# A change to a kernel

A Trainium2 kernel in Tile for eight cores. Each change is traced through the code before it is run; then its result is given, and at the end why.

## The inputs

From the reference program:

~~~python
D_MODEL = 2048
BATCH = 1
SEQ = 256
DEPTH = 2
N_META = 16
D_MIX = 2 * D_MODEL
EPS = 1e-6
POOL_WIDTH = D_MIX // 4
POOL_WINDOWS = (2, 4, 8, 16)
POOL_GROUP = POOL_WIDTH // 4
SSD_WIDTH = D_MIX // 2
SSD_HEADDIM = 64
SSD_HEADS = SSD_WIDTH // SSD_HEADDIM
SSD_GROUPS = 4
SSD_STATE = 128
SSD_CONV = 4
SSD_CHUNK = 128
SSD_CONV_DIM = SSD_WIDTH + 2 * SSD_GROUPS * SSD_STATE
ATTN_WIDTH = D_MIX // 4
ATTN_HEADDIM = 128
ATTN_HEADS = ATTN_WIDTH // ATTN_HEADDIM
ATTN_KV_HEADS = 2
IDX_HEADS = 16
IDX_HEADDIM = 64
INDEX_TOPK = 256
Q_BLOCK = 128
ROPE_THETA = 500000.0
ROPE_FRACTION = 4
SPLIT_SIZES = (POOL_WIDTH, POOL_WIDTH,
               SSD_WIDTH, SSD_CONV_DIM, SSD_HEADS,
               ATTN_HEADS * ATTN_HEADDIM,
               ATTN_KV_HEADS * ATTN_HEADDIM,
               ATTN_KV_HEADS * ATTN_HEADDIM,
               ATTN_WIDTH,
               IDX_HEADS * IDX_HEADDIM, IDX_HEADDIM, IDX_HEADS)
D_IN = sum(SPLIT_SIZES)
def setup_float32(seed: int = 0) -> dict:
    key = jax.random.key(0)
    ks = jax.random.split(key, 14)
    f = jnp.float32
    x = jax.random.normal(ks[0], (BATCH, SEQ, D_MODEL), f)
    meta_tokens = jax.random.normal(ks[1], (N_META, D_MODEL), f)
    pre_norm_w = 1.0 + 0.1 * jax.random.normal(ks[2], (DEPTH, D_MODEL), f)
    post_norm_w = 1.0 + 0.1 * jax.random.normal(ks[3], (DEPTH, D_MODEL), f)
    w_in = jax.random.normal(ks[4], (DEPTH, D_MODEL, D_IN), f) * D_MODEL ** -0.5
    pool_w = jax.random.normal(ks[5], (DEPTH, len(POOL_WINDOWS), POOL_GROUP, POOL_GROUP), f) * POOL_GROUP ** -0.5
    pool_scale = 1.0 + 0.1 * jax.random.normal(ks[6], (DEPTH, POOL_WIDTH), f)
    conv_w = jax.random.normal(ks[7], (DEPTH, SSD_CONV, SSD_CONV_DIM), f) * SSD_CONV ** -0.5
    conv_b = 0.01 * jax.random.normal(ks[8], (DEPTH, SSD_CONV_DIM), f)
    dt0 = jnp.exp(jax.random.uniform(ks[9], (DEPTH, SSD_HEADS), f)
                  * (math.log(0.1) - math.log(0.001)) + math.log(0.001))
    dt_bias = dt0 + jnp.log(-jnp.expm1(-dt0))
    a_log = jnp.log(jax.random.uniform(ks[10], (DEPTH, SSD_HEADS), f, minval=1.0, maxval=16.0))
    d_skip = 1.0 + 0.1 * jax.random.normal(ks[11], (DEPTH, SSD_HEADS), f)
    ssd_norm_w = 1.0 + 0.1 * jax.random.normal(ks[12], (DEPTH, SSD_WIDTH), f)
    w_out = jax.random.normal(ks[13], (DEPTH, D_MIX, D_MODEL), f) * D_MIX ** -0.5
    return {'x': x, 'meta_tokens': meta_tokens, 'pre_norm_w': pre_norm_w, 'post_norm_w': post_norm_w,
            'w_in': w_in, 'pool_w': pool_w, 'pool_scale': pool_scale, 'conv_w': conv_w, 'conv_b': conv_b,
            'dt_bias': dt_bias, 'a_log': a_log, 'd_skip': d_skip, 'ssd_norm_w': ssd_norm_w, 'w_out': w_out}
def setup_float32(seed=0):
    import zlib
    import numpy as np
    out = dict(_drawn_inputs(seed))
    spreads = {}
    factors = {'conv_b': 4.119}
    for name, (base, spread) in spreads.items():
        noise = np.random.default_rng([zlib.crc32(name.encode()), seed]).standard_normal(out[name].shape)
        drawn = base * np.exp(spread * noise) if base else spread * noise
        out[name] = __import__('jax').numpy.asarray(drawn.astype(out[name].dtype))
    for name, factor in factors.items():
        out[name] = (out[name] * factor).astype(out[name].dtype)
    return out
def setup_inputs():
    return {k: jnp.asarray(v).astype(jnp.bfloat16) for k, v in setup_float32(0).items()}
~~~

## The kernel

This version passes the check below. Parts that the changes do not touch are left out, as marked.

~~~python
import math
import numpy as np
import ml_dtypes
from concourse import mybir, bass
BF = mybir.dt.bfloat16
F32 = mybir.dt.float32
AF = mybir.ActivationFunctionType
OP = mybir.AluOpType
AX = mybir.AxisListType
G8 = [list(range(8))]
T = 272
TT = [(0, 128), (128, 128), (256, 16)]
D = 2048
NK = 16
# ... lines 15 to 27 left out
def _consts():
    t = np.arange(T)
    ident = np.eye(128, dtype=np.float32)
    ones = np.ones((128, 128), np.float32)
    pq = np.zeros((128, 128), np.float32)
# ... lines 33 to 35 left out
    pi = np.zeros((128, 128), np.float32)
# ... lines 37 to 40 left out
    dk = np.zeros((128, 128), np.float32)
    pk = np.zeros((128, 128), np.float32)
    for i in range(64):
        dk[i, i] = dk[i, 64 + i] = 1.0
    pk[:64, :64] = pi[:64, :64]
    pk[:64, 64:] = pi[:64, :64]
    delta = np.zeros((128, 34), np.float32)
# ... lines 48 to 50 left out
    U = _pad_rows((t[:, None] <= t[None, :]).astype(np.float32)).reshape(128, -1)
    TRI = _pad_rows((t[:, None] > t[None, :]).astype(np.float32)).reshape(128, -1)
# ... lines 53 to 57 left out
    cb = np.concatenate([ones, pq, pi, dk, pk, delta, U, TRI, gm], axis=1)
# ... lines 59 to 64 left out
    def rope(rot, d, reps):
        half = rot // 2
        inv = np.power(np.float32(500000.0), -(np.arange(half, dtype=np.float32) * 2.0 / rot)).astype(np.float32)
        ang = t.astype(np.float32)[None, :] * inv[:, None]
        c = np.ones((d, T), np.float32)
        s = np.zeros((d, T), np.float32)
        c[:half] = np.cos(ang)
        c[half:rot] = np.cos(ang)
        s[:half] = np.sin(ang)
        s[half:rot] = np.sin(ang)
        return np.tile(c, (reps, 1)), np.tile(s, (reps, 1))
    cq, sq = rope(32, 128, 1)
# ... lines 77 to 96 left out
def kernel(tc, ins, outs):
# ... lines 98 to 108 left out
    vp = nc.vector.partition_id()
    gp = nc.gpsimd.partition_id()
    import contextlib
    es = contextlib.ExitStack()
    with es:
# ... lines 114 to 120 left out
        def ps_mm(shape, dt=F32, name="pmm"):
            return psA.tile(shape, dt, name=name, tag="mm")
        def ps_ix(shape, dt=F32, name="pix"):
            return psI.tile(shape, dt, name=name, tag="ix")
        def ps_cv(shape, dt=F32, name="pcv"):
            return psC.tile(shape, dt, name=name, tag="cv")
        def ps_at(shape, dt=F32, name="pat"):
            return psT.tile(shape, dt, name=name, tag="at")
        act_last = [None]
        def aord(i):
            if act_last[0] is not None:
                tc.add_manual_dep(i.ins, act_last[0].ins.name,
                                  mybir.DependencyInfo(mybir.DependencyClass.NoSync, mybir.DependencyReason.DATA), reason="actset")
            act_last[0] = i
            return i
        def lnexp_set():
            aord(nc.scalar.preload_act_table_set("natural_log_exp_and_others"))
# ... lines 138 to 158 left out
        cb = cpool.tile([128, cb_np.shape[1]], BF, name="cb")
        def C(n, w=None):
            o, k = off[n]
            return cb[:, o:o + (w or k)]
        ident, ones, identf = idt[:], C("ones"), idtf[:]
# ... lines 164 to 168 left out
        W = [{}, {}]
# ... lines 170 to 181 left out
        def load_small(l):
            t = wpool.tile([128, NK, 128], BF, name=f"w{l}_small", tag="w_small")
            W[l]["small"] = t
            nc.vector.memset(t[:, :, 64:128], 0.0)
            for (dst, src, n) in ((0, 8224 + (qd // 2) * 256 + kvh * 128 + (qd % 2) * 64, 64),
                                  (64, 7168 + sp * 4, 4), (96, 10784 + sp * 8, 8), (104, 10848 + sp * 2, 2)):
                wdma(t[:, :, dst:dst + n], WIN[l][:, :, bass.ds(src, n)], depth=8 if l == 0 else 2)
        P = [{}, {}]
        def load_params(l):
# ... lines 191 to 196 left out
            for i, nm in enumerate(("a_log", "dt_bias", "d_skip")):
                q.dma_start(out=ab[:, 4 * i:4 * i + 4], in_=ins[nm][l:l + 1, bass.ds(gp * 4, 4)].broadcast_to([128, 4]))
# ... lines 199 to 202 left out
            for i, src in enumerate((gp * 256, gp * 256 + 128, bcsrc)):
                q.dma_start(out=pr[32 + 4 * i:36 + 4 * i, :], in_=ins["conv_w"][l][:, bass.ds(src, 128)])
            q.dma_start(out=pr[44:46, :], in_=ins["conv_b"][l, bass.ds(gp * 256, 256)].rearrange("(m p) -> m p", p=128))
            q.dma_start(out=pr[46:47, :], in_=ins["conv_b"][l:l + 1, bass.ds(bcsrc, 128)])
            q.dma_start(out=pr[47:48, :], in_=ins["pool_scale"][l:l + 1, bass.ds(gp * 128, 128)])
            q.dma_start(out=pr[48:50, :], in_=ins["ssd_norm_w"][l, bass.ds(gp * 256, 256)].rearrange("(m p) -> m p", p=128))
        def prep_params(l):
            d = P[l]
            pt = ps_cv([128, 50], BF, name="ppar")
            nc.tensor.transpose(pt[:], d["rows"][:], ident[:50, :50])
            c = cpool.tile([128, 52], F32, name=f"p{l}_cols")
            nc.vector.tensor_copy(c[:, 0:50], pt[:])
            for i in range(2):
                for hh in range(2):
                    nc.vector.tensor_copy(c[hh * 64:hh * 64 + 64, 50 + i:51 + i], d["ab"][hh * 64:hh * 64 + 64, 8 + 2 * i + hh:9 + 2 * i + hh])
            d["prew"], d["postw"] = c[:, 0:16], c[:, 16:32]
            d["cw"] = [[c[:, 32 + 4 * i + k:33 + 4 * i + k] for k in range(4)] + [c[:, 44 + i:45 + i]] for i in range(3)]
            d["sc"] = [c[:, 47 + i:48 + i] for i in range(5)]
            dg = cpool.tile([128, 3, 4, 128], BF, name=f"diag{l}", tag="diag")
            for i in (2, 0, 1):
                for k in range(4):
                    nc.gpsimd.tensor_scalar(out=dg[:, i, k, :], in0=ident, scalar1=d["cw"][i][k], scalar2=None, op0=OP.mult)
            d["diag"] = dg
        def load_rest(l):
            t = wpool.tile([128, 2, 128], BF, name=f"w{l}_pw")
            nc.sync.dma_start(out=t[:], in_=ins["pool_w"][l].rearrange("g c d -> (g c) d")[bass.ds(grp * 256, 256), bass.ds(par * 128, 128)].rearrange("(k p) d -> p k d", p=128))
            W[l]["pw"] = t
            t = wpool.tile([128, 4, D], BF, name=f"w{l}_out", tag=f"w_out{l}")
            W[l]["out"] = t
            wdma(t[:, 0, :], w_out[l][bass.ds(sp * 128, 128), :], depth=3 if l == 0 else 2)
            wdma(t[:, 1, :], w_out[l][bass.ds(sp * 256 + 1024, 128), :], depth=3 if l == 0 else 2)
            wdma(t[:, 2, :], w_out[l][bass.ds(sp * 256 + 1152, 128), :], depth=3 if l == 0 else 2)
            wdma(t[:, 3, :], w_out[l][bass.ds(sp * 128 + 3072, 128), :], depth=3 if l == 0 else 2)
# ... lines 236 to 238 left out
        for l in range(2):
            load_small(l)
            load_params(l)
            load_w(l, "iq", [(0, sp * 128 + 9760, 128)], 128)
            if l == 0:
                wdma(cf[:], cf_d[:, :])
                wdma(cb[:], cb_d[:, :])
            load_w(l, "bc", [(0, par * 512 + grp * 128 + 6144, 128)], 128)
            load_w(l, "pv", [(0, sp * 128, 128)], 128)
            if l == 0:
                wdma(pcb[:], pcb_d[bass.ds(sp * 128, 128), :])
                wdma(pcf[:], pcf_d[bass.ds(sp * 128, 128), :])
            load_w(l, "x", [(0, sp * 256 + 4096, 256)], 256)
            load_w(l, "aq", [(0, sp * 128 + 7200, 128)], 128)
            load_w(l, "z", [(0, sp * 256 + 2048, 256)], 256)
            load_w(l, "pg", [(0, sp * 128 + 1024, 128)], 128)
# ... lines 255 to 260 stand in the diff
        nc.vector.tensor_copy(prewf[:], ppw[:])
        uT = xpool.tile([128, NK, T], BF, name="uT", tag="u")
        ss0 = xpool.tile([128, 3], F32, name="ss0")
        rs0 = xpool.tile([128, 3], F32, name="rs0")
        junk = xpool.tile([128, D], BF, name="junk")
        for m in range(NK):
            pt = ps_mm([128, T], BF, name="ptx")
            for i, (t0, n) in enumerate(TT):
                nc.tensor.transpose(pt[:, t0:t0 + n], xt[i][:n, m * 128:(m + 1) * 128], ident[:n, :n])
            nc.vector.tensor_scalar(out=uT[:, m, :], in0=pt[:], scalar1=prewf[:, m:m + 1], scalar2=None, op0=OP.mult)
        for i, (t0, n) in enumerate(TT):
            aord(nc.scalar.activation(junk[:n, :], xt[i][:n, :], AF.Square, accum_out=ss0[:n, i:i + 1]))
        for i, (t0, n) in enumerate(TT):
            aord(nc.scalar.activation(rs0[:n, i:i + 1], ss0[:n, i:i + 1], AF.Ln, bias=epst[:n], scale=1.0 / D))
            aord(nc.scalar.activation(rs0[:n, i:i + 1], rs0[:n, i:i + 1], AF.Exp, scale=-0.5))
        rsr = xpool.tile([128, 8, 34], F32, name="rsr0", tag="rsr")
        prr = ps_cv([128, T], name="prr")
        for i, (t0, n) in enumerate(TT):
            dr = xpool.tile([128, 128], F32, name=f"dr{i}")
            nc.vector.tensor_scalar(out=dr[:n, :n], in0=identf[:n, :n], scalar1=rs0[:n, i:i + 1], scalar2=None, op0=OP.mult)
            nc.tensor.matmul(prr[:, t0:t0 + n], lhsT=onesf[:n, :], rhs=dr[:n, :n], start=True, stop=True)
        nc.vector.tensor_copy(rsr[:].rearrange("p r f -> p (r f)"), prr[:])
        hT = cpool.tile([128, NK, 34], F32, name="hT")
        def own_residual():
            for hf in range(2):
                ph = ps_cv([128, 8, 34], name="ph")
                for m8 in range(8):
                    m = hf * 8 + m8
                    for i, (t0, n) in enumerate(TT):
# ... lines 290 to 296 stand in the diff
                urhs = lambda k: u_all[k // 8][:, :, (k % 8) * 34:(k % 8 + 1) * 34]
# ... lines 298 to 353 stand in the diff
            dtr = wt([128, 3, 4], F32, "dtr")
            nc.vector.tensor_tensor(out=dtr[:], in0=pdt[:], in1=p["ab"][:, 4:8].unsqueeze(1).broadcast_to([128, 3, 4]), op=OP.add)
            dab = wt([128, 3, 4], F32, "dab")
            aord(nc.scalar.activation(dab[:], dtr[:], AF.Abs))
            aord(nc.scalar.activation(dab[:], dab[:], AF.Exp, scale=-1.0))
            aord(nc.scalar.activation(dab[:], dab[:], AF.Ln, bias=1.0))
            dt = wt([128, 3, 4], F32, "dt")
            nc.vector.scalar_tensor_tensor(out=dt[:], in0=dtr[:], scalar=0.0, in1=dab[:], op0=OP.max, op1=OP.add)
            Aex = wt([128, 4], F32, "Aex")
# ... lines 363 to 372 stand in the diff
                    nc.vector.tensor_scalar(out=lh[:n, i, 0:w], in0=TRI[:n, i, 0:w], scalar1=da[:n, i, h:h + 1], scalar2=None, op0=OP.mult)
                pd = ps_cv([128, 432], name="pd")
# ... lines 375 to 379 left out
                nc.tensor.matmul(pd[:16, 416:432], lhsT=lh[:16, 2, 256:272], rhs=U[:16, 2, 256:272], start=True, stop=True)
                E = wt([128, 432], BF, f"E{h}")
# ... lines 382 to 397 stand in the diff
                    m = nr * 34
                    pr = ps_ix([128, T], name="pr")
                    nc.tensor.matmul(pr[:m, :], lhsT=qi_r[h2 * 64:(h2 + 1) * 64, r0:r0 + nr, :].rearrange("p r f -> p (r f)"), rhs=ki2[h2 * 64:(h2 + 1) * 64, :], start=True, stop=True)
                    rw = wt([128, T], BF, f"rw{h2}{c}")
                    if (h2 + c) % 2:
# ... lines 403 to 411 stand in the diff
            work = [wt([34, T], F32, f"work{i}") for i in range(2)]
            nc.vector.tensor_tensor(out=work[0][:], in0=psc[:], in1=pcf[:34, :T], op=OP.add)
# ... lines 414 to 418 left out
            selb = wt([34, T], F32, "selb")
            nc.vector.tensor_scalar(out=selb[:], in0=work[0][:], scalar1=-2.0e38, scalar2=NEG, op0=OP.is_gt, op1=OP.mult)
# ... lines 421 to 479 stand in the diff
            gps = ps_cv([128, 432], name="gps")
            nc.tensor.matmul(gps[:, 0:272], lhsT=Bt[:, 0:128], rhs=Ct, start=True, stop=True)
# ... lines 482 to 484 left out
            nc.vector.tensor_tensor(out=gmk[:, 0:416], in0=gps[:, 0:416], in1=C("gm")[:, 0:416], op=OP.mult)
            nc.vector.tensor_tensor(out=gmk[:16, 416:432], in0=gps[:16, 416:432], in1=C("gm")[:16, 416:432], op=OP.mult)
            Ms = []
            for h in range(4):
                M = wt([128, 432], BF, f"M{h}")
# ... lines 490 to 536 stand in the diff
                pyd = ps_cv([128, T], name="pyd")
                for hh in range(2):
# ... lines 539 to 541 left out
                    c0 = h * 64
                    nc.tensor.matmul(o, lhsT=xdt[:, 0, c0:c0 + 64], rhs=M[:, 0:272], start=True, stop=False)
                    nc.tensor.matmul(o[:, 128:272], lhsT=xdt[:, 1, c0:c0 + 64], rhs=M[:, 272:416], start=False, stop=False)
                    nc.tensor.matmul(o[:, 256:272], lhsT=xdt[:16, 2, c0:c0 + 64], rhs=M[:16, 416:432], start=False, stop=True)
# ... lines 546 to 551 stand in the diff
            ssr = wt([1, T], F32, "ssr")
            nc.vector.tensor_copy(ssr[:], pss[:])
            ss_all = wt([8, T], F32, "ss_all")
            with tc.collective(replica_groups=G8, shared_outs=[ss_all[:]], sems=1, stream="b") as cc:
# ... lines 556 to 561 stand in the diff
            aord(nc.scalar.activation(rsg[:], prs[:], AF.Ln, bias=epst[:], scale=1.0 / 512))
            aord(nc.scalar.activation(rsg[:], rsg[:], AF.Exp, scale=-0.5))
            for i in range(2):
# ... lines 565 to 573 stand in the diff
                    nc.tensor.matmul(pl[:qn, k0:k0 + kn], lhsT=maskT[:kn, kt, q0:q0 + qn], rhs=ident[:kn, :kn], start=False, stop=kt == qt)
                st = wt([128, 4], F32, f"st{qt}")
                nc.vector.tensor_reduce(out=st[:qn, 0:1], in_=pl[:qn, :kend], axis=AX.X, op=OP.max)
                nc.vector.tensor_scalar(out=st[:qn, 1:2], in0=st[:qn, 0:1], scalar1=-scale, scalar2=None, op0=OP.mult)
                Pt = wt([128, T], BF, f"Pt{qt}")
# ... lines 579 to 589 stand in the diff
            nc.vector.tensor_tensor(out=mix[:, 3, :], in0=po[:], in1=ags[:], op=OP.mult)
            osb_t = wt([128, 4, 8, 136], BF, "osb_t")
# ... lines 592 to 597 stand in the diff
                    po_ = ps_mm([128, T], name="pout")
                    for k in range(4):
                        nc.tensor.matmul(po_[:], lhsT=Wl["out"][:, k, m * 128:(m + 1) * 128], rhs=mix[:, k, :], start=k == 0, stop=k == 3)
                    dst = osb_t[:, pc, :, m4 * 34:(m4 + 1) * 34]
                    src = po_[:].rearrange("p (s f) -> p s f", s=8)
                    if m % 2:
                        nc.scalar.copy(dst, src)
                    else:
                        nc.vector.tensor_copy(dst, src)
                with tc.collective(replica_groups=G8, shared_outs=[orv[pc][:]], sems=1, stream="ab"[pc % 2]) as cc:
# ... lines 608 to 620 stand in the diff
                    nc.tensor.matmul(pq_[:], lhsT=ones, rhs=sqt[:, m // 4, (m % 4) * 34:(m % 4 + 1) * 34], start=m == 0, stop=m == 15)
                aord(nc.scalar.activation(r, pq_[:], AF.Ln, bias=epst[:], scale=1.0 / D))
                aord(nc.scalar.activation(r, r, AF.Exp, scale=-0.5))
            r1 = wt([128, 34], F32, "r1")
            token_rs(sq, r1[:])
            def post_add(dst, m0, nm):
                nc.vector.tensor_tensor(out=t1[:, m0:m0 + nm, :], in0=t1[:, m0:m0 + nm, :], in1=r1[:].unsqueeze(1).broadcast_to([128, nm, 34]), op=OP.mult)
                nc.vector.tensor_tensor(out=dst, in0=hT[:, m0:m0 + nm, :], in1=t1[:, m0:m0 + nm, :], op=OP.add)
            if l == 0:
                prep_params(1)
                ub = wt([128, 2, 8, 34], BF, "ub")
                sq2 = wt([128, 4, 136], BF, "sq2")
                u_all = [xpool.tile([128, 8, 272], BF, name=f"u_all{i}", tag=("junk", "u")[i]) for i in range(2)]
# ... lines 634 to 639 stand in the diff
                        inc = cc.remote_dma_broadcast_einops(u_all[h][:], ub[:, h].rearrange("p m f -> p (m f)"), remote_sem=rc, repeat="R p f -> S p R f")
# ... lines 641 to 646 stand in the diff
                    inc = cc.remote_dma_broadcast_einops(rsr[:], r2[:], remote_sem=rc, repeat="R p f -> S p R f")
                    cc.wait_inc(rc, inc, acquire=[rsr[:]])
            else:
# ... lines 650 to 653 left out
                for a in range(4):
                    post_add(hb[:, a * 4:a * 4 + 4, :], a * 4, 4)
                    pf = ps_ix([34, 512], BF, name="pf")
                    for b in range(4):
                        nc.tensor.transpose(pf[:, b * 128:(b + 1) * 128], hb[:, a * 4 + b, :], ident)
                    ot = wt([34, 512], BF, f"ot{a}")
                    nc.scalar.copy(ot[:], pf[:])
                    with tc.collective(replica_groups=G8, shared_outs=[oq[a]], sems=1, stream="ab"[a % 2]) as cc:
                        (rc,) = cc.sems
                        inc = cc.remote_dma_broadcast_einops(oq[a], ot[:], remote_sem=rc, repeat="R p f -> S p R f")
                        cc.wait_inc(rc, inc, acquire=[oq[a]])
# ... lines 665 to 667 left out
~~~

## The check

Each version is built for the chip and then run in the instruction-level simulator with its race detector on. The run must end, and the outputs must be finite and agree with the reference within bounds. A version can fail by a data race, a semaphore race, a deadlock, NaN or inf, wrong values, a read of memory that it has not written, or a refusal by the build. The simulator fills memory that was never written with NaN and refuses most reads of bytes that still belong to an earlier tile. Tile gives a tile its slot at its first write; tiles of one tag take their slots in the order in which the code first writes them, while other ready work may be reordered; a deadlock over slots is found when the kernel is built. The race detector takes semaphore waits and drains, with what follows from them, as order. Queue order serves between TensorE's matmuls and transposes, except in the row-tile case below; on another engine it does not order a compute instruction's write after an earlier compute instruction's read, whatever the distance. It also counts as data races, when nothing orders them, two engines on one PSUM bank and 32-partition quadrant, reads included; two matmuls from different row tiles of one tiling mode into one bank and quadrant; and two Pool instructions in which different Q7 cores both read or both write the same 16 partitions, the cores being counted from each operand's start partition. A wait on an engine's compute instruction covers its earlier compute instructions. Most reads of SBUF or PSUM bytes last written under another tensor's name are refused, padding included.

## Change 1, to the kernel above

~~~diff
--- before.py
+++ after.py
@@ -255,6 +255,7 @@
             load_w(l, "ag", [(0, sp * 128 + 8736, 128)], 128)
             load_rest(l)
         Cq, Sq, Ci, Si = (cf[:, i * T:(i + 1) * T] for i in range(4))
+        es.enter_context(tc.manual_schedule(engines={mybir.EngineType.PE}))
         prewf = cpool.tile([128, NK], F32, name="prewf")
         ppw = ps_cv([128, 16], BF, name="ppw")
         nc.tensor.transpose(ppw[:], pw0[:], ident[:16, :16])
@@ -290,7 +291,32 @@
                         nc.tensor.matmul(ph[:, m8, :], lhsT=xt[i][:n, m * 128:(m + 1) * 128],
                                          rhs=pcb[:n, 3 * T + i * 34:3 * T + (i + 1) * 34], start=i == 0, stop=i == 2)
                 nc.vector.tensor_copy(hT[:, hf * 8:(hf + 1) * 8, :], ph[:])
+        class Bg:
+            def __init__(self, items):
+                self.items, self.done, self.g = list(items), set(), self.gen()
+            def gen(self):
+                for nm, w, c0, evac in self.items:
+                    ps = ps_mm([128, T], name="pproj")
+                    for k in range(NK):
+                        nc.tensor.matmul(ps[:], lhsT=W[cur[0]][w][:, k, c0:c0 + 128], rhs=urhs(k), start=k == 0, stop=k == NK - 1)
+                        if k == NK - 1:
+                            evac(ps)
+                            self.done.add(nm)
+                        yield
+            def run(self, n):
+                for _ in range(n):
+                    if next(self.g, 0) == 0:
+                        return
+            def until(self, nm):
+                while nm not in self.done:
+                    next(self.g)
+        cur = [0]
+        def warm(n):
+            pw = ps_at([128, T], name="pwarm")
+            for _ in range(n):
+                nc.tensor.matmul(pw[:], lhsT=ident, rhs=cb[:, 0:T], start=True, stop=True)
         for l in range(2):
+            cur[0] = l
             if l == 0:
                 urhs = lambda k: uT[:, k, :]
             else:
@@ -298,56 +324,72 @@
             rrow = rsr[:].rearrange("p r f -> p (r f)")
             p = P[l]
             Wl = W[l]
-            n_ = lambda s: f"{s}"
             TAGS = {"bcy_all": "big1", "osb_t": "big1", "orv0": "kv_all", "orv1": "yg", "orv2": "bcg", "ot0": "E0", "ot1": "E1", "ot2": "E2", "ot3": "E3", "hb": "ub", "sq": "sqt", "sq2": "sqt", "ysq": "sqt", "selb": "rp1"}
             def wt(shape, dt, name):
                 if name[:2] == "lh":
                     return wk.tile(shape, dt, name=name, tag="lh", bufs=2)
                 return wk.tile(shape, dt, name=name, tag=TAGS.get(name, name))
-            def proj(name, c0=0):
-                ps = ps_mm([128, T], name="pproj")
-                for k in range(NK):
-                    nc.tensor.matmul(ps[:], lhsT=Wl[name][:, k, c0:c0 + 128], rhs=urhs(k), start=k == 0, stop=k == NK - 1)
-                return ps
-            ps = proj("small")
-            smb = wt([128, T], BF, "smb")
-            smf = wt([128, 384], F32, "smf")
-            nc.vector.memset(smf[64:96, T:384], 0.0)
-            nc.vector.tensor_tensor(out=smb[:], in0=ps[:], in1=rrow, op=OP.mult)
-            nc.vector.tensor_tensor(out=smf[64:96, 0:T], in0=ps[64:96, :], in1=rrow[64:96, :], op=OP.mult)
-            crs = wt([128, T], F32, "crs")
-            srs = wt([128, T], F32, "srs")
-            nc.gpsimd.tensor_tensor(out=crs[:], in0=Cq, in1=rrow, op=OP.mult)
-            nc.gpsimd.tensor_tensor(out=srs[:], in0=Sq, in1=rrow, op=OP.mult)
-            if l == 0:
-                prep_params(0)
-            def rope(outap, x_ps_or_sb, xb, perm, cc, s_, pst):
+            def rope(outap, x_, xb, perm, cc, s_, pst):
                 psw = pst([128, T], name="psw")
                 nc.tensor.matmul(psw[:], lhsT=perm, rhs=xb, start=True, stop=True)
                 t1 = wt([128, T], F32, "rp1")
                 t2 = wt([128, T], F32, "rp2")
-                nc.vector.tensor_tensor(out=t1[:], in0=x_ps_or_sb, in1=cc, op=OP.mult)
+                nc.vector.tensor_tensor(out=t1[:], in0=x_, in1=cc, op=OP.mult)
                 nc.vector.tensor_tensor(out=t2[:], in0=psw[:], in1=s_, op=OP.mult)
                 nc.vector.tensor_tensor(out=outap, in0=t1[:], in1=t2[:], op=OP.add)
-            ps = proj("iq")
+            smb = wt([128, T], BF, "smb")
+            smf = wt([128, 384], F32, "smf")
+            crs = wt([128, T], F32, "crs")
+            srs = wt([128, T], F32, "srs")
             iqb = wt([128, T], BF, "iqb")
-            nc.scalar.copy(iqb[:], ps[:])
             qi = wt([128, 8, 34], BF, "qi")
-            rope(qi[:].rearrange("p s f -> p (s f)"), ps[:], iqb[:], C("pi"), Ci, Si, ps_ix)
             kv_all = wt([64, 8, T], BF, "kv_all")
             ik_all = wt([64, T], BF, "ik_all")
             qi_r = wt([128, 8, 34], BF, "qi_r")
             iw_r = wt([2, 8, 34], BF, "iw_r")
-            with tc.collective(replica_groups=G8, shared_outs=[ik_all[:], qi_r[:], iw_r[:]], sems=1, stream="a") as cc:
-                (rc,) = cc.sems
-                inc = cc.remote_dma_broadcast_einops(ik_all[:], smb[96:104, :], remote_sem=rc, repeat="R p f -> S (R p) f")
-                inc += cc.remote_dma_broadcast_einops(iw_r[:], smb[104:106, :].rearrange("p (s f) -> p s f", s=8), remote_sem=rc, rearrange="R p S f -> S p R f")
-                inc += cc.remote_dma_broadcast_einops(qi_r[:], qi[:], remote_sem=rc, rearrange="R p S f -> S p R f")
-                cc.wait_inc(rc, inc, acquire=[ik_all[:], qi_r[:], iw_r[:]])
-            with tc.collective(replica_groups=G8, shared_outs=[kv_all[:]], sems=1, stream="b") as cc:
-                (rc,) = cc.sems
-                inc = cc.remote_dma_broadcast_einops(kv_all[:], smb[0:64, :], remote_sem=rc, repeat="R p f -> S p R f")
-                cc.wait_inc(rc, inc, acquire=[kv_all[:]])
+            xps = [wt([128, T + 3], BF, f"xpad{i}") for i in range(3)]
+            pvb = wt([128, T], BF, "pvb")
+            aqb = wt([128, T], BF, "aqb")
+            zs = wt([128, 2, T], BF, "zs")
+            pgs = wt([128, T], BF, "pgs")
+            ags = wt([128, T], BF, "ags")
+            hold = {}
+            def ev_small(ps):
+                nc.vector.memset(smf[64:96, T:384], 0.0)
+                nc.vector.tensor_tensor(out=smb[:], in0=ps[:], in1=rrow, op=OP.mult)
+                with tc.collective(replica_groups=G8, shared_outs=[ik_all[:], iw_r[:]], sems=1, stream="a") as cc:
+                    (rc,) = cc.sems
+                    inc = cc.remote_dma_broadcast_einops(ik_all[:], smb[96:104, :], remote_sem=rc, repeat="R p f -> S (R p) f")
+                    inc += cc.remote_dma_broadcast_einops(iw_r[:], smb[104:106, :].rearrange("p (s f) -> p s f", s=8), remote_sem=rc, rearrange="R p S f -> S p R f")
+                    cc.wait_inc(rc, inc, acquire=[ik_all[:], iw_r[:]])
+                nc.vector.tensor_tensor(out=smf[64:96, 0:T], in0=ps[64:96, :], in1=rrow[64:96, :], op=OP.mult)
+            def ev_iq(ps):
+                nc.scalar.copy(iqb[:], ps[:])
+                hold["iq"] = ps
+            def ev_x(i):
+                def f(ps):
+                    nc.vector.memset(xps[i][:, 0:3], 0.0)
+                    nc.vector.tensor_tensor(out=xps[i][:, 3:], in0=ps[:], in1=rrow, op=OP.mult)
+                return f
+            def ev_pv(ps):
+                nc.vector.tensor_tensor(out=pvb[:], in0=ps[:], in1=rrow, op=OP.mult)
+            def ev_aq(ps):
+                nc.scalar.copy(aqb[:], ps[:])
+                hold["aq"] = ps
+            def ev_silu(outap, nm):
+                def f(ps):
+                    zr = wt([128, T], BF, nm)
+                    nc.vector.tensor_tensor(out=zr[:], in0=ps[:], in1=rrow, op=OP.mult)
+                    aord(nc.scalar.activation(outap, zr[:], AF.Silu))
+                return f
+            bg = Bg([("small", "small", 0, ev_small), ("iq", "iq", 0, ev_iq), ("bc", "bc", 0, ev_x(2)), ("pv", "pv", 0, ev_pv),
+                     ("x0", "x", 0, ev_x(0)), ("x1", "x", 128, ev_x(1)), ("aq", "aq", 0, ev_aq),
+                     ("z0", "z", 0, ev_silu(zs[:, 0, :], "zr0")), ("z1", "z", 128, ev_silu(zs[:, 1, :], "zr1")),
+                     ("pg", "pg", 0, ev_silu(pgs[:], "pgr")), ("ag", "ag", 0, ev_silu(ags[:], "agr"))])
+            bg.until("small")
+            nc.gpsimd.tensor_tensor(out=crs[:], in0=Cq, in1=rrow, op=OP.mult)
+            nc.gpsimd.tensor_tensor(out=srs[:], in0=Sq, in1=rrow, op=OP.mult)
+            bg.run(6)
             pdt = ps_cv([128, 3, 4], name="pdt")
             for i in range(3):
                 nc.tensor.matmul(pdt[:, i, :], lhsT=smf[64:68, i * 128:(i + 1) * 128], rhs=identf[64:68, 64:68], start=True, stop=True)
@@ -363,10 +405,38 @@
             aord(nc.scalar.activation(Aex[:], p["ab"][:, 0:4], AF.Exp))
             da = wt([128, 3, 4], F32, "da")
             nc.vector.scalar_tensor_tensor(out=da[:], in0=dt[:], scalar=-1.0, in1=Aex[:].unsqueeze(1).broadcast_to([128, 3, 4]), op0=OP.mult, op1=OP.mult)
+            bg.until("iq")
+            bg.run(4)
+            rope(qi[:].rearrange("p s f -> p (s f)"), hold["iq"][:], iqb[:], C("pi"), Ci, Si, ps_ix)
+            with tc.collective(replica_groups=G8, shared_outs=[qi_r[:]], sems=1, stream="b") as cc:
+                (rc,) = cc.sems
+                inc = cc.remote_dma_broadcast_einops(qi_r[:], qi[:], remote_sem=rc, rearrange="R p S f -> S p R f")
+                cc.wait_inc(rc, inc, acquire=[qi_r[:]])
+            with tc.collective(replica_groups=G8, shared_outs=[kv_all[:]], sems=1, stream="a") as cc:
+                (rc,) = cc.sems
+                inc = cc.remote_dma_broadcast_einops(kv_all[:], smb[0:64, :], remote_sem=rc, repeat="R p f -> S p R f")
+                cc.wait_inc(rc, inc, acquire=[kv_all[:]])
+            bg.run(4)
+            ki2 = wt([128, T], BF, "ki2")
+            pk1 = ps_ix([128, T], name="pk1")
+            nc.tensor.matmul(pk1[:], lhsT=C("dk")[:64], rhs=ik_all[:], start=True, stop=True)
+            rope(ki2[:], pk1[:], ik_all[:], C("pk")[:64], Ci, Si, ps_ix)
+            chunks = [(0, 3), (3, 3), (6, 2)]
+            pw_ = ps_ix([128, 3, 2], name="pw_")
+            wcol = wt([128, 3, 2], F32, "wcol")
+            for c, (r0, nr) in enumerate(chunks):
+                nc.tensor.matmul(pw_[:nr * 34, c, :], lhsT=iw_r[:, r0:r0 + nr, :].rearrange("p r f -> p (r f)"), rhs=ident[0:2, 0:2], start=True, stop=True)
+            nc.vector.tensor_copy(wcol[:102], pw_[:102])
+            dws = {}
+            for h2 in range(2):
+                for c, (r0, nr) in enumerate(chunks):
+                    dw = wt([128, 34], BF, f"dw{h2}{c}")
+                    nc.vector.tensor_scalar(out=dw[:nr * 34, :], in0=C("delta")[:nr * 34, :], scalar1=wcol[:nr * 34, c, h2:h2 + 1], scalar2=None, op0=OP.mult)
+                    dws[h2, c] = dw
             U = C("U").rearrange("p (k t) -> p k t", k=3)
             TRI = C("TRI").rearrange("p (k t) -> p k t", k=3)
             Es = []
-            for h in range(4):
+            def decay(h):
                 lh = wt([128, 3, T], BF, f"lh{h}")
                 for i, w in enumerate((128, 256, 272)):
                     n = TT[i][1]
@@ -382,16 +452,12 @@
                 aord(nc.scalar.activation(E[:, 0:416], pd[:, 0:416], AF.Exp))
                 aord(nc.scalar.activation(E[:16, 416:432], pd[:16, 416:432], AF.Exp))
                 Es.append(E)
-            ki2 = wt([128, T], BF, "ki2")
-            pk1 = ps_ix([128, T], name="pk1")
-            nc.tensor.matmul(pk1[:], lhsT=C("dk")[:64], rhs=ik_all[:], start=True, stop=True)
-            rope(ki2[:], pk1[:], ik_all[:], C("pk")[:64], Ci, Si, ps_ix)
-            chunks = [(0, 3), (3, 3), (6, 2)]
-            pw_ = ps_ix([128, 3, 2], name="pw_")
-            wcol = wt([128, 3, 2], F32, "wcol")
-            for c, (r0, nr) in enumerate(chunks):
-                nc.tensor.matmul(pw_[:nr * 34, c, :], lhsT=iw_r[:, r0:r0 + nr, :].rearrange("p r f -> p (r f)"), rhs=ident[0:2, 0:2], start=True, stop=True)
-                nc.vector.tensor_copy(wcol[:nr * 34, c, :], pw_[:nr * 34, c, :])
+            if l == 0:
+                prep_params(0)
+            decay(0)
+            bg.run(3)
+            decay(1)
+            bg.run(3)
             rws = []
             for h2 in range(2):
                 for c, (r0, nr) in enumerate(chunks):
@@ -403,9 +469,8 @@
                         nc.scalar.activation(rw[:m, :], pr[:m, :], AF.Relu)
                     else:
                         nc.vector.tensor_scalar(out=rw[:m, :], in0=pr[:m, :], scalar1=0.0, scalar2=None, op0=OP.max)
-                    dw = wt([128, 34], BF, f"dw{h2}{c}")
-                    nc.vector.tensor_scalar(out=dw[:m, :], in0=C("delta")[:m, :], scalar1=wcol[:m, c, h2:h2 + 1], scalar2=None, op0=OP.mult)
-                    rws.append((rw, m, dw))
+                    rws.append((rw, m, dws[h2, c]))
+                    bg.run(2)
             psc = ps_ix([34, T], name="psc")
             for i, (rw, m, dw) in enumerate(rws):
                 nc.tensor.matmul(psc[:], lhsT=dw[:m, :], rhs=rw[:m, :], start=i == 0, stop=i == 5)
@@ -421,59 +486,75 @@
             selm = wt([34, 384], BF, "selm")
             nc.vector.memset(selm[:, T:], 0.0)
             nc.vector.tensor_tensor(out=selm[:, :T], in0=selb[:], in1=pcf[:34, :T], op=OP.min)
-            pms = ps_ix([128, 3, 34], BF, name="pms")
-            for i in range(3):
-                nc.tensor.transpose(pms[:, i, :], selm[:, i * 128:(i + 1) * 128], ident[:34, :34])
-            mts = wt([128, 102], BF, "mts")
-            nc.vector.tensor_copy(mts[:], pms[:].rearrange("p a b -> p (a b)"))
-            mt_all = wt([128, 8, 102], BF, "mt_all")
-            with tc.collective(replica_groups=G8, shared_outs=[mt_all[:]], sems=1, stream="a") as cc:
-                (rc,) = cc.sems
-                inc = cc.remote_dma_broadcast_einops(mt_all[:], mts[:], remote_sem=rc, repeat="R p f -> S p R f")
-                cc.wait_inc(rc, inc, acquire=[mt_all[:]])
-            maskT = wt([128, 3, 8, 34], BF, "maskT")
-            nc.vector.tensor_copy(maskT[:], mt_all[:].rearrange("p r (k j) -> p k r j", k=3))
-            maskT = maskT[:].rearrange("p k r j -> p k (r j)")
-            if l == 0:
-                own_residual()
-            diag = p["diag"]
-            def conv_silu(ps, i, outap):
-                xp = wt([128, T + 3], BF, f"xpad{i}")
-                nc.vector.memset(xp[:, 0:3], 0.0)
-                nc.vector.tensor_tensor(out=xp[:, 3:], in0=ps[:], in1=rrow, op=OP.mult)
+            def conv_silu(i, outap):
                 pc = ps_cv([128, T], name="pconv")
                 for k in range(4):
-                    nc.tensor.matmul(pc[:], lhsT=diag[:, i, k, :], rhs=xp[:, k:k + T], start=k == 0, stop=k == 3)
+                    nc.tensor.matmul(pc[:], lhsT=p["diag"][:, i, k, :], rhs=xps[i][:, k:k + T], start=k == 0, stop=k == 3)
                 aord(nc.scalar.activation(outap, pc[:], AF.Silu, bias=p["cw"][i][4]))
+            bg.run(2)
+            decay(2)
+            bg.run(2)
+            decay(3)
+            bg.until("bc")
+            bg.run(5)
             bcy = wt([128, 2, T], BF, "bcy")
-            conv_silu(proj("bc"), 2, bcy[:, 0, :])
-            ps = proj("pv")
-            pvb = wt([128, T], BF, "pvb")
-            nc.vector.tensor_tensor(out=pvb[:], in0=ps[:], in1=rrow, op=OP.mult)
+            conv_silu(2, bcy[:, 0, :])
+            bg.until("pv")
+            bg.run(5)
             pvt_ps = ps_cv([128, 3, 128], BF, name="pvt_ps")
             pvt = wt([128, 3, 128], BF, "pvt")
             for i, (t0, n) in enumerate(TT):
                 nc.tensor.transpose(pvt_ps[:n, i, :], pvb[:, t0:t0 + n], ident)
-                nc.vector.tensor_copy(pvt[:n, i, :], pvt_ps[:n, i, :])
+            nc.scalar.copy(pvt[:, 0:2, :], pvt_ps[:, 0:2, :])
+            nc.scalar.copy(pvt[:16, 2, :], pvt_ps[:16, 2, :])
+            bg.run(5)
             py = ps_cv([128, T], name="py")
             for i, (t0, n) in enumerate(TT):
                 nc.tensor.matmul(py[:, t0:], lhsT=pvt[:n, i, :], rhs=pcb[:n, i * T + t0:(i + 1) * T], start=i == 0, stop=i == 2)
-            nc.vector.tensor_copy(bcy[:, 1, :], py[:])
+            nc.scalar.copy(bcy[:, 1, :], py[:])
             bcy_all = wt([128, 8, 2 * T], BF, "bcy_all")
             with tc.collective(replica_groups=G8, shared_outs=[bcy_all[:]], sems=1, stream="b") as cc:
                 (rc,) = cc.sems
                 inc = cc.remote_dma_broadcast_einops(bcy_all[:], bcy[:].rearrange("p a t -> p (a t)"), remote_sem=rc, repeat="R p f -> S p R f")
                 cc.wait_inc(rc, inc, acquire=[bcy_all[:]])
             xs = wt([128, 2, T], BF, "xs")
-            for i in range(2):
-                conv_silu(proj("x", i * 128), i, xs[:, i, :])
+            bg.until("x0")
+            bg.run(5)
+            conv_silu(0, xs[:, 0, :])
+            bg.until("x1")
+            bg.run(5)
+            conv_silu(1, xs[:, 1, :])
+            if l == 0:
+                prep_params(1)
+            bg.run(6)
             xdt = wt([128, 3, 256], BF, "xdt")
+            px = ps_cv([128, 3, 256], BF, name="px")
             for i, (t0, n) in enumerate(TT):
-                px = ps_cv([128, 256], BF, name="px")
                 for j in range(2):
-                    nc.tensor.transpose(px[:n, j * 128:(j + 1) * 128], xs[:, j, t0:t0 + n], ident)
-                nc.vector.tensor_tensor(out=xdt[:n, i, :].rearrange("p (h c) -> p h c", h=4), in0=px[:n, :].rearrange("p (h c) -> p h c", h=4),
-                                        in1=dt[:n, i, :].unsqueeze(2).broadcast_to([n, 4, 64]), op=OP.mult)
+                    nc.tensor.transpose(px[:n, i, j * 128:(j + 1) * 128], xs[:, j, t0:t0 + n], ident)
+            for n, a, b in ((128, 0, 2), (16, 2, 3)):
+                nc.vector.tensor_tensor(out=xdt[:n, a:b, :].rearrange("p i (h c) -> p (i h) c", h=4), in0=px[:n, a:b, :].rearrange("p i (h c) -> p (i h) c", h=4),
+                                        in1=dt[:n, a:b, :].rearrange("p i h -> p (i h)").unsqueeze(2).broadcast_to([n, 4 * (b - a), 64]), op=OP.mult)
+            kraw = wt([128, T], BF, "kraw")
+            vraw = wt([64, 2, T], BF, "vraw")
+            kv4 = (vp // 4) * 4
+            nc.vector.tensor_copy(kraw[0:64, :], kv_all[:, bass.ds(kv4, 1), :].rearrange("p a t -> p (a t)"))
+            nc.vector.tensor_copy(kraw[64:128, :], kv_all[:, bass.ds(kv4 + 1, 1), :].rearrange("p a t -> p (a t)"))
+            nc.vector.tensor_copy(vraw[:], kv_all[:, bass.ds(kv4 + 2, 2), :])
+            kT = wt([128, T], BF, "kT")
+            rope(kT[:], kraw[:], kraw[:], C("pq"), Cq, Sq, ps_at)
+            bg.until("aq")
+            bg.run(4)
+            qT = wt([128, T], BF, "qT")
+            rope(qT[:], hold["aq"][:], aqb[:], C("pq"), crs[:], srs[:], ps_at)
+            bg.run(4)
+            vt = wt([128, 3, 128], BF, "vt")
+            pv = ps_at([128, 3, 128], BF, name="pv")
+            for i, (t0, n) in enumerate(TT):
+                for j in range(2):
+                    nc.tensor.transpose(pv[:n, i, j * 64:(j + 1) * 64], vraw[:, j, t0:t0 + n], ident[:64, :64])
+            nc.scalar.copy(vt[:, 0:2, :], pv[:, 0:2, :])
+            nc.scalar.copy(vt[:16, 2, :], pv[:16, 2, :])
             bcg = wt([128, 2, 2 * T], BF, "bcg")
             nc.vector.tensor_copy(bcg[:], bcy_all[:, bass.ds((vp // 2) * 2, 2), :])
             Bt, Ct = bcg[:, 0, 0:T], bcg[:, 1, 0:T]
@@ -490,47 +571,7 @@
                 nc.vector.tensor_tensor(out=M[:, 0:416], in0=Es[h][:, 0:416], in1=gmk[:, 0:416], op=OP.mult)
                 nc.vector.tensor_tensor(out=M[:16, 416:432], in0=Es[h][:16, 416:432], in1=gmk[:16, 416:432], op=OP.mult)
                 Ms.append(M)
-            ps = proj("aq")
-            aqb = wt([128, T], BF, "aqb")
-            nc.scalar.copy(aqb[:], ps[:])
-            qT = wt([128, T], BF, "qT")
-            rope(qT[:], ps[:], aqb[:], C("pq"), crs[:], srs[:], ps_at)
-            kraw = wt([128, T], BF, "kraw")
-            vraw = wt([64, 2, T], BF, "vraw")
-            kv4 = (vp // 4) * 4
-            nc.vector.tensor_copy(kraw[0:64, :], kv_all[:, bass.ds(kv4, 1), :].rearrange("p a t -> p (a t)"))
-            nc.vector.tensor_copy(kraw[64:128, :], kv_all[:, bass.ds(kv4 + 1, 1), :].rearrange("p a t -> p (a t)"))
-            nc.vector.tensor_copy(vraw[:], kv_all[:, bass.ds(kv4 + 2, 2), :])
-            kT = wt([128, T], BF, "kT")
-            rope(kT[:], kraw[:], kraw[:], C("pq"), Cq, Sq, ps_at)
-            vt = wt([128, 3, 128], BF, "vt")
-            for i, (t0, n) in enumerate(TT):
-                pv = ps_at([128, 128], BF, name="pv")
-                for j in range(2):
-                    nc.tensor.transpose(pv[:n, j * 64:(j + 1) * 64], vraw[:, j, t0:t0 + n], ident[:64, :64])
-                nc.vector.tensor_copy(vt[:n, i, :], pv[:n, :])
-            zs = wt([128, 2, T], BF, "zs")
-            for i in range(2):
-                ps = proj("z", i * 128)
-                zr = wt([128, T], BF, f"zr{i}")
-                nc.vector.tensor_tensor(out=zr[:], in0=ps[:], in1=rrow, op=OP.mult)
-                aord(nc.scalar.activation(zs[:, i, :], zr[:], AF.Silu))
-            ps = proj("pg")
-            pgs = wt([128, T], BF, "pgs")
-            pgr = wt([128, T], BF, "pgr")
-            nc.vector.tensor_tensor(out=pgr[:], in0=ps[:], in1=rrow, op=OP.mult)
-            aord(nc.scalar.activation(pgs[:], pgr[:], AF.Silu))
-            pz = ps_cv([128, T], name="pz")
-            for i in range(2):
-                nc.tensor.matmul(pz[:], lhsT=Wl["pw"][:, i, :], rhs=bcg[:, i, T:2 * T], start=i == 0, stop=i == 1)
-            mix = wt([128, 4, T], BF, "mix")
-            nc.vector.scalar_tensor_tensor(out=mix[:, 0, :], in0=pz[:], scalar=p["sc"][0], in1=pgs[:], op0=OP.mult, op1=OP.mult)
-            ps = proj("ag")
-            ags = wt([128, T], BF, "ags")
-            agr = wt([128, T], BF, "agr")
-            nc.vector.tensor_tensor(out=agr[:], in0=ps[:], in1=rrow, op=OP.mult)
-            aord(nc.scalar.activation(ags[:], agr[:], AF.Silu))
-            lnexp_set()
+            bg.until("z1")
             yg = wt([128, 2, T], F32, "yg")
             ysq = wt([128, 2, T], BF, "ysq")
             for i in range(2):
@@ -546,6 +587,8 @@
                 nc.vector.scalar_tensor_tensor(out=yg[:, i, :], in0=xs[:, i, :], scalar=p["sc"][3 + i], in1=pyd[:], op0=OP.mult, op1=OP.add)
                 nc.vector.tensor_tensor(out=yg[:, i, :], in0=yg[:, i, :], in1=zs[:, i, :], op=OP.mult)
                 nc.scalar.activation(ysq[:, i, :], yg[:, i, :], AF.Square)
+                bg.run(4)
+            bg.run(4)
             pss = ps_cv([1, T], name="pss")
             for i in range(2):
                 nc.tensor.matmul(pss[:], lhsT=ones[:, 0:1], rhs=ysq[:, i, :], start=i == 0, stop=i == 1)
@@ -556,6 +599,27 @@
                 (rc,) = cc.sems
                 inc = cc.remote_dma_broadcast_einops(ss_all[:], ssr[:], remote_sem=rc, repeat="R p f -> S (R p) f")
                 cc.wait_inc(rc, inc, acquire=[ss_all[:]])
+            pms = ps_ix([128, 3, 34], BF, name="pms")
+            for i in range(3):
+                nc.tensor.transpose(pms[:, i, :], selm[:, i * 128:(i + 1) * 128], ident[:34, :34])
+            mts = wt([128, 102], BF, "mts")
+            nc.vector.tensor_copy(mts[:], pms[:].rearrange("p a b -> p (a b)"))
+            mt_all = wt([128, 8, 102], BF, "mt_all")
+            with tc.collective(replica_groups=G8, shared_outs=[mt_all[:]], sems=1, stream="a") as cc:
+                (rc,) = cc.sems
+                inc = cc.remote_dma_broadcast_einops(mt_all[:], mts[:], remote_sem=rc, repeat="R p f -> S p R f")
+                cc.wait_inc(rc, inc, acquire=[mt_all[:]])
+            maskT = wt([128, 3, 8, 34], BF, "maskT")
+            nc.vector.tensor_copy(maskT[:], mt_all[:].rearrange("p r (k j) -> p k r j", k=3))
+            maskT = maskT[:].rearrange("p k r j -> p k (r j)")
+            bg.until("pg")
+            pz = ps_cv([128, T], name="pz")
+            for i in range(2):
+                nc.tensor.matmul(pz[:], lhsT=Wl["pw"][:, i, :], rhs=bcg[:, i, T:2 * T], start=i == 0, stop=i == 1)
+            mix = wt([128, 4, T], BF, "mix")
+            nc.vector.scalar_tensor_tensor(out=mix[:, 0, :], in0=pz[:], scalar=p["sc"][0], in1=pgs[:], op0=OP.mult, op1=OP.mult)
+            bg.until("ag")
+            lnexp_set()
             prs = ps_cv([128, T], name="prs")
             nc.tensor.matmul(prs[:], lhsT=pcf[:8, T:T + 128], rhs=ss_all[:], start=True, stop=True)
             rsg = wt([128, T], F32, "rsg")
@@ -565,9 +629,10 @@
                 nc.vector.scalar_tensor_tensor(out=mix[:, 1 + i, :], in0=yg[:, i, :], scalar=p["sc"][1 + i], in1=rsg[:], op0=OP.mult, op1=OP.mult)
             PT = wt([128, 3, T], BF, "PT")
             scale = 128.0 ** -0.5
+            Pts = []
             for qt, (q0, qn) in enumerate(TT):
-                kend = TT[qt][0] + TT[qt][1]
-                pl = ps_ix([128, T], name="pl")
+                kend = q0 + qn
+                pl = (ps_ix, ps_ix, ps_at)[qt]([128, T], name="pl")
                 nc.tensor.matmul(pl[:qn, :kend], lhsT=qT[:, q0:q0 + qn], rhs=kT[:, :kend], start=True, stop=False)
                 for kt in range(qt + 1):
                     k0, kn = TT[kt]
@@ -579,11 +644,20 @@
                 nc.scalar.activation(Pt[:qn, :kend], pl[:qn, :kend], AF.Exp, bias=st[:qn, 1:2], scale=scale, accum_out=st[:qn, 2:3])
                 nc.vector.reciprocal(st[:qn, 3:4], st[:qn, 2:3])
                 nc.vector.tensor_scalar(out=Pt[:qn, :kend], in0=Pt[:qn, :kend], scalar1=st[:qn, 3:4], scalar2=None, op0=OP.mult)
+                Pts.append(Pt)
+            if l == 0:
+                own_residual()
+            else:
+                warm(16)
+            ptp = ps_cv([128, 3, T], BF, name="ptp")
+            for qt, (q0, qn) in enumerate(TT):
                 for kt in range(qt + 1):
                     k0, kn = TT[kt]
-                    ptp = ps_at([128, 128], BF, name="ptp")
-                    nc.tensor.transpose(ptp[:kn, :qn], Pt[:qn, k0:k0 + kn], ident[:qn, :qn])
-                    nc.vector.tensor_copy(PT[:kn, kt, q0:q0 + qn], ptp[:kn, :qn])
+                    nc.tensor.transpose(ptp[:kn, kt, q0:q0 + qn], Pts[qt][:qn, k0:k0 + kn], ident[:qn, :qn])
+            nc.vector.tensor_copy(PT[:, 0, :], ptp[:, 0, :])
+            nc.scalar.copy(PT[:, 1, 128:], ptp[:, 1, 128:])
+            nc.scalar.copy(PT[:16, 2, 256:], ptp[:16, 2, 256:])
+            warm(3)
             po = ps_at([128, T], name="po")
             for kt, (k0, kn) in enumerate(TT):
                 nc.tensor.matmul(po[:, k0:], lhsT=vt[:kn, kt, :], rhs=PT[:kn, kt, k0:], start=kt == 0, stop=kt == 2)
@@ -592,6 +666,13 @@
             orv = [wt([128, 8, 136], BF, f"orv{i}") for i in range(4)]
             sq = wt([128, 4, 136], BF, "sq")
             t1 = wt([128, 16, 34], F32, "nt1")
+            def reduce(pc):
+                pr_ = ps_cv([128, 136], name="pred")
+                for r in range(8):
+                    nc.tensor.matmul(pr_[:], lhsT=ident, rhs=orv[pc][:, r, :], start=r == 0, stop=r == 7)
+                nc.scalar.activation(sq[:, pc, :], pr_[:], AF.Square)
+                nc.vector.tensor_tensor(out=t1[:, pc * 4:pc * 4 + 4, :], in0=pr_[:].rearrange("p (m f) -> p m f", m=4),
+                                        in1=p["postw"][:, pc * 4:pc * 4 + 4].unsqueeze(2).broadcast_to([128, 4, 34]), op=OP.mult)
             for pc in range(4):
                 for m4 in range(4):
                     m = pc * 4 + m4
@@ -608,13 +689,14 @@
                     (rc,) = cc.sems
                     inc = cc.remote_dma_broadcast_einops(orv[pc][:], osb_t[:, pc], remote_sem=rc, rearrange="R p S f -> S p R f")
                     cc.wait_inc(rc, inc, acquire=[orv[pc][:]])
-            for pc in range(4):
-                pr_ = ps_cv([128, 136], name="pred")
-                for r in range(8):
-                    nc.tensor.matmul(pr_[:], lhsT=ident, rhs=orv[pc][:, r, :], start=r == 0, stop=r == 7)
-                nc.scalar.activation(sq[:, pc, :], pr_[:], AF.Square)
-                nc.vector.tensor_tensor(out=t1[:, pc * 4:pc * 4 + 4, :], in0=pr_[:].rearrange("p (m f) -> p m f", m=4),
-                                        in1=p["postw"][:, pc * 4:pc * 4 + 4].unsqueeze(2).broadcast_to([128, 4, 34]), op=OP.mult)
+                if pc == 2:
+                    reduce(0)
+            reduce(1)
+            warm(4)
+            reduce(2)
+            warm(4)
+            reduce(3)
+            warm(2)
             def token_rs(sqt, r):
                 pq_ = ps_at([128, 34], name="ptok")
                 for m in range(16):
@@ -634,6 +716,8 @@
                 for h in range(2):
                     post_add(hT[:, h * 8:h * 8 + 8, :], h * 8, 8)
                     nc.vector.tensor_tensor(out=ub[:, h], in0=hT[:, h * 8:h * 8 + 8, :], in1=P[1]["prew"][:, h * 8:h * 8 + 8].unsqueeze(2).broadcast_to([128, 8, 34]), op=OP.mult)
+                    if h == 1:
+                        warm(8)
                     aord(nc.scalar.activation(sq2[:, 2 * h:2 * h + 2, :], hT[:, h * 8:h * 8 + 8, :].rearrange("p (a m) f -> p a (m f)", a=2), AF.Square))
                     with tc.collective(replica_groups=G8, shared_outs=[u_all[h][:]], sems=1, stream="ab"[h]) as cc:
                         (rc,) = cc.sems
@@ -641,6 +725,7 @@
                         cc.wait_inc(rc, inc, acquire=[u_all[h][:]])
                 r2 = wt([128, 34], F32, "r2")
                 token_rs(sq2, r2[:])
+                warm(24)
                 rsr = xpool.tile([128, 8, 34], F32, name="rsr1", tag="rsr")
                 with tc.collective(replica_groups=G8, shared_outs=[rsr[:]], sems=1, stream="a") as cc:
                     (rc,) = cc.sems
~~~

### Trace

1. Inventory, in diff order.
- `manual_schedule` pins PE to program order.
- `Bg` yields the eleven projections one matmul at a time (tag `mm`). `warm` writes an `at` tile that is never read.
- `proj` goes; evacuations become `ev_*` functions. The collective on stream a carries `ik_all`, `iw_r`; `qi_r` moves to its own on b; `kv_all` moves to a.
- `ki2`, `pw_`, `wcol`, the `dw` tiles move ahead of the decay part. `wcol` is now filled by one copy, `wcol[:102], pw_[:102]`.
- `decay(h)` becomes a function; `prep_params(0)` moves later; a `prep_params(1)` is added in layer 0.
- `pvt`, `vt`, `px`, `ptp` become one PSUM tile each with merged evacuations.
- The mask exchange moves after the `ss_all` exchange; `pl` for qt=2 uses `at`; `own_residual` moves after the logits; `reduce` is split; warm calls are added.

2. Does `Bg` write and finish each projection? `until("small")` advances k=0..15. At k=15 `evac(ps)` runs, `done.add` follows, then the generator yields. `run(6)` does iq k=0..5; `until("iq")` does k=6..15. `run(4)` does bc k=0..3. The last, `until("ag")`, stops after ag's k=15, before `mix` is read by the output projection. Weights come from `W[cur[0]]`, set at each layer's start, and `urhs` is reassigned before the new generator is made. All sixteen matmuls occur in order with start only at k=0.

3. Can PE order and `mm` slots lock? `hold["iq"]` stays live while bc's first four matmuls open a second `mm` tile; then `rope` reads the held one. Likewise `hold["aq"]` with z0 open. Two slots are enough, and no third projection opens before either rope. The pool's `bufs` line is left out, so one slot would be a question the page cannot settle; nothing printed shows only one.

4. Do new readers come after writers in trace order? `smb` is written before both collectives that send it. `qi_r` and `ik_all` are acquired before `pr` and `pk1`. `xps[2]` gets its three zero columns and its data in `ev_x(2)`, before `conv_silu(2, ...)`; x0 and x1 have `until` first. `zs` follows `until("z1")`, `pgs` follows `until("pg")`, `ags` follows `until("ag")`. Each closes on its own `until` line.

5. Merged `wcol` copy. The chunks are `[(0, 3), (3, 3), (6, 2)]`. The writes are `pw_[:nr * 34, c, :]`: c=0 writes partitions 0..101, c=1 writes 0..101, c=2 has nr=2 and writes 0..67. The new reader is `nc.vector.tensor_copy(wcol[:102], pw_[:102])`, which takes all three c on partitions 0..101. Who writes `pw_[68:102, 2, :]`, bytes 16..23 of those partitions?
No memset precedes, and no other instruction names `pw_`. A matmul of 68 output rows does touch quadrant 2 (partitions 64..95). The Trainium skill's PSUM page says the inactive partitions of a written quadrant get their bit set with the data untouched, so no data arrives there; partitions 96..101 are in a quadrant that matmul does not touch at all.

6. What lies in those bytes? Layer 0's `ix` tiles before `pw_` are the `psw` of qi, `pk1`, and the `psw` of ki2, each [128, 272] F32, covering bytes 0..1087 of all partitions. If `pw_` takes one of their slots, bytes 16..23 on 68..101 belong to that earlier tile; if it takes a fresh slot, they were never written. Both are reads the check refuses. The removed line copied `wcol[:nr * 34, c, :]` per chunk, which stopped at 68 for c=2. Downstream use is limited to `wcol[:nr * 34, c, ...]`, so the values do not reach an output, but the read itself occurs in the copy, on every schedule.

7. The other merged copies, same question. `pvt_ps[:, 0:2, :]` has n=128 for i=0,1, and `[:16, 2, :]` matches n=16. `pv` is the same, with j=0,1 filling 128 columns. `px` is read as 128 partitions for i 0..1 and 16 for i=2; it is 1536 bytes, one bank. `ptp` is 1632 bytes; `ptp[:, 0, :]` is filled by qt=0,1,2 on 0:128, 128:256, 256:272, `ptp[:, 1, 128:]` by qt=1,2, and `ptp[:16, 2, 256:]` by qt=2. Later matmuls read `PT[:kn, kt, k0:]`, which is what was copied. These are exact; only `pw_` is ragged.

8. `prep_params(1)` is now called twice: after `conv_silu(1, ...)` and still in the unchanged `if l == 0:` block near the end. The first call's `diag1` shares tag `diag` with `diag0`, whose last readers in layer 0 are the convolutions just before it. The second call rewrites the same values, and `P[1]` then points at the newer tiles before layer 1 reads them. `p0_cols` is still needed afterwards for `sc` and `postw`; it has another name, so a conflict would need the two columns tiles to share a tag, which no printed line gives. Redundant, with no shown cycle.

9. Tags and `at`. `selb` shares `rp1`: the ki2 rope has read its t1 by then, and the next rope follows `selm`. `orv0` on `kv_all`, `orv1` on `yg`, `orv2` on `bcg` come after the last reads of those. `sq2` on `sqt` follows `token_rs(sq, ...)`. `u_all` on `junk`/`u` comes after ag, the last reader of `uT`. `pl` of qt=2 in `at` is read by DVE and ACT only; the next `at` tile, `warm`, waits on those and on nothing later in PE order. `warm` needs no reader and writes an initialized `cb` product.

10. Engines and operands. The new ACT copies read PSUM and write SBUF, which is allowed; the Pool multiplications read SBUF only (`Cq`, `rrow`). DVE products with `px` have one PSUM input. No new PSUM pairing escapes the tile dependencies.

11. Weighing: the certain fault is the `wcol[:102]` copy reading `pw_[68:102, 2, :]`, met in layer 0 on any schedule. A slot deadlock at build would come earlier but rests only on unseen pool lines. The forecast is a refused read of memory that this tile did not write.

Verdict before the run: it reads memory that it has not written, or goes out of bounds (chance of passing: 5 in 100).

### Result

The version read memory that it had not written, or went out of bounds.

~~~text
concourse.bass_interp.WorkerFailure: Worker process crashed during simulation: 1 (exit code 1), 2 (exit code 1), 3 (exit code 1), 4 (exit code 1), 5 (exit code 1), 7 (exit code 1), 8 (exit code 1)
Worker 1 raised RuntimeError: Attempt to read data for psum tensor pw__479 (id: 26) accessed memory that's potentially conflicting with
- pk1_470 (line 124, id: 24)
(The other workers' errors are in this exception's `raised`, and on stderr.)
~~~

## Trying a fix

Step 5 found this fault: the refused `pw__479` read is `wcol[:102], pw_[:102]`, whose third chunk was written on 68 partitions only. `pk1_470` is the earlier `ix` tile of step 6, so the slot was reused. Each chunk must be read only over its written partitions.

~~~diff
--- before.py
+++ after.py
@@ -427,5 +427,6 @@
             for c, (r0, nr) in enumerate(chunks):
                 nc.tensor.matmul(pw_[:nr * 34, c, :], lhsT=iw_r[:, r0:r0 + nr, :].rearrange("p r f -> p (r f)"), rhs=ident[0:2, 0:2], start=True, stop=True)
-            nc.vector.tensor_copy(wcol[:102], pw_[:102])
+            nc.vector.tensor_copy(wcol[:102, 0:2, :], pw_[:102, 0:2, :])
+            nc.vector.tensor_copy(wcol[:68, 2, :], pw_[:68, 2, :])
             dws = {}
             for h2 in range(2):
~~~

The two copies read 102 partitions for chunks 0 and 1 and 68 for chunk 2, exactly what the matmuls wrote. The `dw` operations read no further. No tile or PSUM space is added, only one small Vector copy. The other merged copies match their writes, as step 7 holds. What remains is a second fault hidden behind the early stop, such as a race or a value error after the indexer; the printed order shows none. Chance of passing: 80 in 100.

The patched version passed the check.

The pass confirms that the partial third chunk was the fault that stopped the run and that nothing behind it fails the check; the patched version was not run on a chip. The patch cures the fault by removing the read, adds no order, and gives up only part of the merge: two copies instead of one. Filling the missing partitions of `pw_` before the copy would also do, at the price of another write.

## Why change 1 failed

The check's own rule decides the case: most reads of bytes last written under another tensor's name are refused, this Vector copy's included, even where the values go unused. Before the change the copy stood inside the chunk loop and took its extent from `nr`, so it stopped where each matmul's output stopped.

On a chip the read would return old PSUM contents into `wcol[68:102, 2, :]`. Each consumer stops at 68 for c = 2, so those values reach nothing.

The trace in hindsight. Step 5 decided it, with the right partitions and bytes; step 6 rightly showed that the stray values have no consumer. Step 6 left open whether the slot was reused or fresh; the message settles reuse.

One phrase of step 1 is false, without effect on the verdict: `pvt_ps` did not become one PSUM tile, since it was one [128, 3, 128] tile before the change and only its evacuation was merged.

Step 3 rested on the left-out `bufs` line of the `mm` pool, and step 8 on the slots of `cpool`, whose opening line is left out too. The second `prep_params(1)` call and the `mm` order both stand in the patched version and do not fail there. The merged copies that step 7 found exact stand in it as well.

To carry over. When per-chunk PSUM copies are merged into one, compare the merged extent with what each chunk's matmul writes, above all the shorter last chunk: unwritten partitions are refused even if no later instruction uses them.
